# A change to a kernel

A Trainium2 kernel in raw Bass. Each change is traced through the code before it is run; then its result is given, and at the end why.

## The inputs

From the reference program:

~~~python
D_MODEL = 1024
BATCH = 1
SEQ = 512
DEPTH = 1
DEC_BATCH = 1
DEC_SEQ = 1024
PAST_LEN = 128
D_RNN = 1280
N_LRU_BLOCKS = 8
LRU_BLOCK = D_RNN // N_LRU_BLOCKS
LRU_C = 8.0
LRU_CONV_W = 4
LRU_CONV_PAD = (2, 1)
HEAD_DIM = 128
N_HEADS = D_MODEL // HEAD_DIM
N_KV_HEADS = 2
GROUP = N_HEADS // N_KV_HEADS
WINDOW = 128
BLOCK = 128
N_BUCKETS = 32
MAX_DISTANCE = 128
Q_DIM = N_HEADS * HEAD_DIM
KV_DIM = N_KV_HEADS * HEAD_DIM
D_FF = 3 * D_MODEL
FFN_CONV_W = 3
FFN_CONV_PAD = (1, 1)
ALPHA = (2.0 * DEPTH) ** 0.25
BETA = (8.0 * DEPTH) ** -0.25
LN_EPS = 1e-5
NEG_INF = -1e30
SPLIT_SIZES = (D_RNN, D_RNN, Q_DIM, KV_DIM, KV_DIM, D_MODEL, D_MODEL)
SPLIT_IDX = tuple(sum(SPLIT_SIZES[:i + 1]) for i in range(len(SPLIT_SIZES) - 1))
D_IN = sum(SPLIT_SIZES)
V_OFF = 2 * D_RNN + Q_DIM + KV_DIM
kernel_name = "hybrid_rglru_swa_encoder"
~~~

The reference program's inputs, by name, type and shape:

~~~text
x_prompt: float32 [1, 512, 1024]
x_sample: float32 [1, 1024, 1024]
rel_table: float32 [32, 8]
w_in: float32 [1, 1024, 6144]
b_in: float32 [1, 6144]
w_lru_conv: float32 [1, 4, 1280]
b_lru_conv: float32 [1, 1280]
w_rg_a: float32 [1, 2, 8, 160, 160]
b_rg_a: float32 [1, 2, 8, 160]
w_rg_x: float32 [1, 2, 8, 160, 160]
b_rg_x: float32 [1, 2, 8, 160]
lru_lambda: float32 [1, 2, 1280]
w_lru_out: float32 [1, 1280, 1024]
attn_sink: float32 [1, 8]
w_attn_out: float32 [1, 1024, 1024]
w_o: float32 [1, 1024, 1024]
b_o: float32 [1, 1024]
ln1_g: float32 [1, 1024]
ln1_b: float32 [1, 1024]
w_up: float32 [1, 1024, 6144]
b_up: float32 [1, 6144]
w_ffn_conv: float32 [1, 3, 6144]
b_ffn_conv: float32 [1, 6144]
w_down: float32 [1, 3072, 1024]
b_down: float32 [1, 1024]
ln2_g: float32 [1, 1024]
ln2_b: float32 [1, 1024]
~~~

## The kernel

This version passes the check below. Parts that the changes do not touch are left out, as marked.

~~~python
import math
from contextlib import ExitStack, contextmanager
import numpy as np
import concourse.bass as bass
from concourse import mybir
F32 = mybir.dt.float32
F32R = mybir.dt.float32r
ALU = mybir.AluOpType
ACT = mybir.ActivationFunctionType
P = 128
D_MODEL = 1024
KD = D_MODEL // P
# ... lines 13 to 15 left out
REST = BLOCK_CH - P
HALF = P // REST
# ... lines 18 to 20 left out
GROUP = HEADS // KV
D_FF = 3 * D_MODEL
FT = D_FF // P
FG = 4
NG = FT // FG
CH = 512
SLAB = RT * P
GATEW = BLOCK_CH * 4
BAND = 3 * P
# ... lines 30 to 32 left out
EPS = 1e-5
NEG = -1e30
SEQS = (1024, 512)
NAMES = ("x_sample", "x_prompt")
TMAX = max(SEQS)
# ... lines 38 to 46 left out
EARLY = 4
# ... lines 48 to 63 left out
SLOT = UP_SLOT + DOWN_SLOT
# ... lines 65 to 90 left out
def build(nc, A, out):
    ctx = ExitStack()
    with ctx:
# ... lines 94 to 106 left out
        small = place("small", [P, 240])
        raw = [place(f"raw{i}", [P, SLAB]) for i in range(2)]
# ... lines 109 to 112 left out
        gs = place("gs", [96, GATEW], F32R)
# ... lines 114 to 130 left out
        X = [wide, narrow]
# ... lines 132 to 138 left out
        sig = [place(f"sig{i}", [P, TMAX]) for i in range(4)]
# ... lines 140 to 142 left out
        sig_rest = place("sig_rest", [P, TMAX])
# ... lines 144 to 160 left out
        bias = place("bias", [P, GROUP, BAND])
# ... lines 162 to 180 left out
        acc = place("acc", [P, TMAX // P, D_MODEL])
        at_h = spot[0]
        HH = place("HH", [P, FG, TMAX], F32R)
        HL = place("HL", [P, FG, TMAX], F32R)
        at_v = spot[0]
        v_raw = place("v_raw", [P, TMAX + 2])
# ... lines 187 to 192 stand in the diff
        part(at_v)
        g2 = place("g2", [P, D_MODEL])
        part(at_v + 2 * TMAX * 4)
        b2 = place("b2", [P, D_MODEL])
        part(at_h + 3 * TMAX * 4)
        g1_row = place("g1_row", [P, D_MODEL])
# ... lines 199 to 212 left out
        ps = ctx.enter_context(nc.psum_tensor("ps", [P, 8, CH], F32))
# ... lines 214 to 223 left out
        z_dram = [scratch(f"z_dram{q}", (KD, P, T)) for q, T in enumerate(SEQS)]
        def sem(name):
            return ctx.enter_context(nc.semaphore(name))
        class PerSeq:
            every = []
            def __init__(self, name):
                self.sem = sem(name)
# ... lines 231 to 236 stand in the diff
        w_saved = [sem(f"w_saved{i}") for i in range(5)]
        wo_saved = sem("wo_saved")
        gs_saved = sem("gs_saved")
        w_landed = [sem(f"w_landed{i}") for i in range(13)]
        split_done = sem("split_done")
        pool_step = sem("pool_step")
        slab_done = sem("slab_done")
        consts_in = sem("consts_in")
        consts_ready = sem("consts_ready")
        rel_mm = sem("rel_mm")
        rel_evac = sem("rel_evac")
        rel_stored = sem("rel_stored")
        exp_lam = sem("exp_lam")
        dve_step = sem("dve_step")
        act_step = sem("act_step")
        phase_end = sem("phase_end")
        x_landed = [sem(f"x_landed{i}") for i in range(KD // 2)]
# ... lines 254 to 275 stand in the diff
        qkv_split = PerSeq("qkv_split")
        bias_in = PerSeq("bias_in")
# ... lines 278 to 297 left out
        prod_taken = PerSeq("prod_taken")
        mix_split = PerSeq("mix_split")
# ... lines 300 to 311 left out
        up_evac = PerSeq("up_evac")
        conv_done = PerSeq("conv_done")
        gelu_done = PerSeq("gelu_done")
        h_split = PerSeq("h_split")
# ... lines 316 to 322 stand in the diff
        def ln_stat(t):
            return small[:, sm + 8 * t:sm + 8 * t + 8]
# ... lines 325 to 327 left out
        class Order:
            def __init__(self, eng, s):
                self.eng, self.sem, self.count, self.turns = eng, s, 0, 0
            def __call__(self, ins):
                self.count += 1
                ins.then_inc(self.sem, 1)
                self.eng.wait_ge(self.sem, self.turns + self.count)
            @contextmanager
            def loop(self, n, per):
                before = self.count
                with self.eng.Fori(0, n) as i:
# ... lines 339 to 342 left out
                self.count = before + n * per
        def end_phase(eng, number, wait=True):
# ... lines 345 to 357 stand in the diff
            return 2 * T <= TMAX
        def side(buf, jj, T):
            at = (jj % 2) * T if is_short(T) else 0
            return buf[:, at:at + T]
        def side_user(h, jj, T):
            back = 2 if is_short(T) else 1
            k = HALF * h + jj - back
            return None if k < 0 else 5 * (k // HALF) + k % HALF
        REST_TILE = HALF
# ... lines 367 to 378 left out
        def feature_tile(h, jj):
            return BLOCKS + h if jj == REST_TILE else HALF * h + jj
        def behind_gates(h, jj):
            at = slab_at[("gates", h, jj)] + 1
            out = []
            while at < len(order_lru) and order_lru[at][0] != "gates":
                out.append(order_lru[at])
# ... lines 386 to 402 stand in the diff
        def square(d, T):
            if is_short(T):
                return sq[:, d * T:(d + 1) * T]
            return (sq, sig_rest)[d][:, 0:T]
        def store_y(eng, q, T, h, jj):
            tile, number = feature_tile(h, jj), 5 * h + jj
            eng.wait_ge(y_ready[q], number + 2)
            eng.dma_start(yh_dram[q][tile, :, :], tau[number % 2][1][:, 0:T]).then_inc(y_stored[q], 16)
            eng.dma_start(yl_dram[q][tile, :, :], tau[number % 2][0][:, 0:T]).then_inc(y_stored[q], 16)
        with nc.Block() as block:
            @block.sync
            def _(sp):
                def load(s, slot, src, width=D_MODEL):
                    sp.wait_ge(split_done, s + 1)
                    sp.dma_start(raw[slot][:, 0:width], src).then_inc(raw_in[slot], 16)
                def save(s, slot, width=D_MODEL):
                    sp.wait_ge(split_done, s + 3)
                    sp.dma_start(w_split[s, :, :, 0:width], slabs[0][slot][:, :, 0:width].bitcast(F32)).then_inc(
                        w_saved[slot] if slot < 5 else wo_saved, 16)
                def fetch(free, s, slot, width=D_MODEL):
                    sp.wait_ge(slab_done, free)
# ... lines 424 to 432 stand in the diff
                    if jj:
                        store_y(sp, q, T, h, jj - 1)
                T = SEQS[0]
                width_of = [GATEW if e[0] == "gates" else D_MODEL for e in order_lru]
                for n, (kind, h, jj) in enumerate(order_lru):
                    if kind == "gates":
                        load(n, n % 2, A["w_gate"][HALF * h + jj, :, :], GATEW)
                        sp.dma_start(gs_raw[:, :], A["w_gate_rest"][HALF * h + jj, :, :]).then_inc(stack_in, 16)
                    else:
                        load(n, n % 2, A["w_" + kind][feature_tile(h, jj), :, :])
                    if n >= 2:
                        save(n - 2, n % 2, width_of[n - 2])
                        if order_lru[n - 2][0] == "gates":
                            blk = HALF * order_lru[n - 2][1] + order_lru[n - 2][2]
                            sp.dma_start(gs_dram[blk, :, :], gs[:, :].bitcast(F32)).then_inc(gs_saved, 16)
# ... lines 448 to 450 left out
                def two_at_a_time(phase, array, width, width_ahead):
                    s0 = first_slab(0, phase)
                    for k in range(2):
                        load(s0 + k, k, array[k, :, :], width)
                        save(s0 + k - 2, k, width_ahead)
                        if phase == "attn" and order_lru[s0 + k - 2][0] == "gates":
                            sp.dma_start(gs_dram[blk, :, :], gs[:, :].bitcast(F32)).then_inc(gs_saved, 16)
# ... lines 458 to 525 left out
            def _(pool):
# ... lines 527 to 546 left out
                if True:
# ... lines 548 to 567 left out
                    for k in range(KD):
# ... lines 569 to 577 left out
                        pool.tensor_tensor(tail, raw[k % 2][:, 0:D_MODEL], head.bitcast(F32), ALU.subtract).then_inc(split_done, 1)
                        pool.wait_ge(split_done, s0 + k + 3)
                    s0 = first_slab(q, "mlp")
                    def split_mlp(s, n, landed, free, saves):
# ... lines 582 to 586 left out
                        pool.sem_inc(split_begun, 1)
                        order(pool.tensor_scalar(half(0, slot, 0)[:, 0:D_MODEL], raw[n % 2][:, 0:D_MODEL], 1.0, 1.0, ALU.mult, ALU.mult))
                        pool.tensor_tensor(half(0, slot, 1)[:, 0:D_MODEL], raw[n % 2][:, 0:D_MODEL],
                                           half(0, slot, 0)[:, 0:D_MODEL].bitcast(F32), ALU.subtract).then_inc(split_done, 1)
# ... lines 591 to 600 left out
                    with order.loop(NG - 1, 12) as i:
                        for n in range(12):
                            s = s0 + 12 + 12 * i + n
                            split_mlp(s, n, 16 * ((s0 + 12) // 2 + 6 * i + n // 2 + 1), s + 3 - slot_user(n),
                                      use(0, "mlp", n, i + 1) - 1)
                q, T = 1, SEQS[1]
                for k in range(KD):
                    x_q, head, tail = (z[:, k, 0:T] for z in (x_in[q], *X[q]))
# ... lines 609 to 614 stand in the diff
                def bank(group, c):
                    return ps[:, 2 * group + c, :]
                def product(group, T, nk, lhs, rhs, ready=None):
                    last = None
                    for k in range(nk):
                        if ready:
                            ready(k)
                        for n, (wl, xl) in enumerate(((0, 0), (0, 1), (1, 0))):
                            for c in chunks(T):
                                last = nc.tensor.matmul(bank(group, c), lhs(wl, k), rhs(xl, k, c),
# ... lines 625 to 633 left out
                def x_rhs(t, k, c):
                    return X[q][t][:, k, c * CH:(c + 1) * CH]
                def project(group, T, phase, n, nk=KD, rhs=x_rhs, ready=None, g=0):
# ... lines 637 to 644 stand in the diff
                            nc.tensor.matmul(ps[:, hd, :], rel_tab[:, hd * P:(hd + 1) * P], onehot[:, :],
                                             start=True, stop=True).then_inc(rel_mm, 1)
                        pe.wait_ge(rel_evac, HEADS)
                    s0 = first_slab(q, "lru")
                    def proj(e, ready=None):
                        p, n = proj_at[e], slab_at[e]
                        pe.wait_ge(proj_evac[q], p + 1)
                        project(p % 2, T, "lru", n, ready=ready)
                    def gates(h, jj):
                        n = slab_at[("gates", h, jj)]
                        blk = HALF * h + jj
                        slab_in(q, "lru", n)
                        if q:
                            pe.wait_ge(stack_in, 16 * (BLOCKS + blk + 1))
# ... lines 659 to 674 stand in the diff
                        if e[0] == "gates":
                            gates(e[1], e[2])
                        elif e == order_lru[0]:
                            proj(e, lambda k: pe.wait_ge(x_split, KD * q + k + 1))
                        else:
                            proj(e)
                    for m in range(EARLY):
# ... lines 682 to 690 stand in the diff
                    for kv in range(KV):
                        for n in range(EARLY if kv == 0 else 0, 6):
                            g = 6 * kv + n
# ... lines 694 to 707 left out
                        for t in range(nb):
                            last = nc.tensor.transpose(ps[:, 4 + t // 4, (t % 4) * P:(t % 4 + 1) * P],
                                                       qkv[(6 * kv + 5) % 2][:, t * P:(t + 1) * P], ident[:, :])
                        last.then_inc(v_turned[q], 1)
                        pe.wait_ge(qkv_split[q], 5 * (kv + 1))
                        pe.wait_ge(v_split[q], kv + 1)
                        def scores(n, heads):
                            lo, hi = max(0, n - 1), min(nb, n + 2)
                            blk = kv * nb + n
                            for hd in heads:
                                if GROUP * blk + hd >= 2:
                                    pe.wait_ge(scores_out[q], GROUP * blk + hd - 1)
                                for i, (a, b) in enumerate(((QH, KH), (QH, KL), (QL, KH))):
                                    last = nc.tensor.matmul(ps[:, hd % 2, 0:(hi - lo) * P], a[:, hd, n * P:(n + 1) * P],
                                                            b[:, lo * P:hi * P], start=(i == 0), stop=(i == 2))
                                last.then_inc(scores_full[q], 1)
                        def mixture_gates(n, side):
# ... lines 725 to 732 left out
                            for k in range(KD):
                                for i, (wl, xl) in enumerate(((0, 0), (0, 1), (1, 0))):
                                    last = nc.tensor.matmul(ps[:, 2 + side, :],
# ... lines 736 to 740 left out
                        def turn(n):
# ... lines 742 to 745 left out
                            for i in range(hi - lo):
                                if n:
                                    pe.wait_ge(pt_split[q], before)
                                for hd in range(GROUP):
                                    last = nc.tensor.transpose(ps[:, 4 + i, hd * P:(hd + 1) * P],
                                                               probs[blk % 2][:, hd, i * P:(i + 1) * P], ident[:, :])
                                last.then_inc(probs_turned[q], 1)
                        def mix_values(n):
# ... lines 754 to 758 left out
                            for i in range(hi - lo):
                                pe.wait_ge(pt_split[q], before + i + 1)
                                for j, (a, b) in enumerate(((VH, PTH), (VH, PTL), (VL, PTH))):
                                    last = nc.tensor.matmul(ps[:, 7, :], a[:, lo + i, :], b[:, i, :],
# ... lines 763 to 841 left out
                    def up_half(n, side):
# ... lines 843 to 846 left out
                        for k in range(KD):
# ... lines 848 to 852 left out
                            for i, (wl, xl) in enumerate(((0, 0), (0, 1), (1, 0))):
                                last = nc.tensor.matmul(dst, half(q, SLOT[n], wl)[:, k * P:(k + 1) * P],
# ... lines 855 to 857 left out
                    def down_part(g, tt, kk):
# ... lines 859 to 861 left out
                        for n, (wl, xl) in enumerate(((0, 0), (0, 1), (1, 0))):
                            for f in range(2):
                                last = nc.tensor.matmul(ps[:, 2 * pair + f, :], (HH, HL)[xl][:, kk, tt * P:(tt + 1) * P],
# ... lines 865 to 867 left out
                    def down(g, first):
                        for kk in range(FG):
                            for tt in range(first):
# ... lines 871 to 875 left out
                                last = down_part(g, tt, kk)
                                if tt == nt - 1:
                                    last.then_inc(slab_done, 1)
                                elif kk == FG - 1:
                                    last.then_inc(down_full[q], 1)
                        for tt in range(first, nt):
                            if tt >= 4:
                                pe.wait_ge(down_added[q], nt * g + tt - 2)
                            elif tt >= 2:
                                pe.wait_ge(up_evac[q], 8 * g + 7 + tt)
                            for kk in range(FG):
                                last = down_part(g, tt, kk)
                                if tt == nt - 1:
                                    last.then_inc(slab_done, 1)
                                elif kk == FG - 1:
                                    last.then_inc(down_full[q], 1)
# ... lines 892 to 904 left out
                    for n in range(2 * FG):
                        up(NG - 1, n)
                    down(NG - 1, nt // 4 + 1)
                    if q + 1 < len(SEQS):
                        q += 1
                        for n in range(AHEAD):
                            pe.wait_ge(down_added[q - 1], nt * NG + n)
# ... lines 912 to 924 stand in the diff
                                      A[f"xT{q}"][2 * i:2 * i + 2, :, :].rearrange("k p t -> p k t")).then_inc(x_landed[i], 16)
                def head_of_x(q, k):
                    act.wait_ge(x_landed[k // 2], 16 * (q + 1))
                    A1(X[q][0][:, k, 0:SEQS[q]], x_in[q][:, k, 0:SEQS[q]], ACT.Copy).then_inc(x_head_done, 1)
                act.dma_start(cols[:, :], A["cols"]).then_inc(consts_in, 16)
                act.dma_start(ident[:, :], A["ident"]).then_inc(consts_in, 16)
# ... lines 931 to 940 stand in the diff
                        for hd in range(HEADS):
                            act.wait_ge(rel_mm, hd + 1)
                            A1(rel_row[:, hd, :], ps[:, hd, :], ACT.Copy).then_inc(rel_evac, 1)
# ... lines 944 to 946 left out
                        A1(lam_t[1], lam_t[0], ACT.Exp, scale=-1.0).then_inc(exp_lam, 1)
                        for k in range(KD):
# ... lines 949 to 955 stand in the diff
                        A1(dst, psum(n % 2, T), func, bias=b).then_inc(proj_evac[q], 1)
                    def take_channels(h, jj):
                        e, k = ("u", h, jj), HALF * h + jj
                        tile, number = feature_tile(h, jj), channel_at[(h, jj)]
                        if number:
# ... lines 961 to 966 stand in the diff
                        elif k >= 2:
                            act.wait_ge(input_gated[q], 5 * ((k - 2) // HALF) + (k - 2) % HALF + 1)
                        A1((ur if jj == REST_TILE else u[jj % 2])[:, 0:T], u_raw[:, 0:T], ACT.Identity, scale=col("conv_w", tile),
                           bias=col("conv_b", tile)).then_inc(conv_begun[q], 1)
                    def take_gelu(h, jj):
                        last = 5 * (h - 1) + HALF if jj == REST_TILE else side_user(h, jj, T)
                        if last is not None and last >= 0:
                            act.wait_ge(y_ready[q], last + 2)
# ... lines 975 to 978 left out
                    def decays(h, jj, r):
                        n, tile = 5 * h + jj, feature_tile(h, jj)
                        for d in range(2):
                            act.wait_ge(y_stored[q], 32 * n)
                            A1(tau[n % 2][d][:, 0:T], r[d], ACT.Tanh, scale=decay_n[:, bass.ds(d * RT + tile, 1)]).then_inc(decay_done[q], 1)
                        for d in range(2):
                            act.wait_ge(decay_done[q], 6 * n + d + 1)
                            A1(r[d], r[d], ACT.Exp, scale=decay_p[:, bass.ds(d * RT + tile, 1)]).then_inc(decay_done[q], 1)
                        for d in range(2):
                            act.wait_ge(decay_done[q], 6 * n + d + 3)
                            if d and jj < REST_TILE and not is_short(T):
                                act.wait_ge(rest_moved[q], 64 * (HALF * h + jj + 2))
                            A1(square(d, T), r[d], ACT.Square).then_inc(decay_done[q], 1)
                    def roots(h, jj):
                        n = 5 * h + jj
                        for d in range(2):
                            act.wait_ge(q_ready[q], 2 * n + d + 1)
# ... lines 996 to 1003 stand in the diff
                        for jj in range(HALF):
                            blk = HALF * h + jj
                            last = side_user(h, jj, T)
                            for m in range(4):
# ... lines 1008 to 1021 stand in the diff
                            if h and jj == 0:
                                store_y(act, q, T, 0, REST_TILE)
                            roots(h, jj)
                            if jj < HALF - 1:
                                for e in behind_gates(h, jj):
                                    take(*e)
                        take("g", h, HALF - 1)
                        act.wait_ge(rest_moved[q], 64 * (HALF * h + HALF + 1))
# ... lines 1030 to 1033 left out
                        store_y(act, q, T, h, HALF - 1)
                        if h == 0:
                            take("u", 1, 1)
                            stack_rests(act, q, T, 1, 0)
# ... lines 1038 to 1043 stand in the diff
                    def mix_gate(m, slab, src):
                        act.wait_ge(slab_done, slab + 3)
                        if m >= 2:
                            act.wait_ge(mix_stored[m % 2][q], 16 * (m // 2))
                        A1(mix_out[m % 2][:, 0:T], src, ACT.Identity, bias=col("b_mix", m)).then_inc(mix_taken[q], 1)
# ... lines 1049 to 1051 left out
                    for kv in range(KV):
# ... lines 1053 to 1056 left out
                        for n in range(6):
                            g = 6 * kv + n
                            act.wait_ge(slab_done, s0 + KV_AT[kv] + n + 3)
                            group = n if g < EARLY else g % 2
# ... lines 1061 to 1065 left out
                            if n < GROUP:
                                A1(qkv[g % 2][:, 0:T], psum(group, T), ACT.Identity, scale=SCALE,
                                   bias=q_bias[:, GROUP * kv + n:GROUP * kv + n + 1]).then_inc(qkv_evac[q], 1)
                            else:
                                A1(qkv[g % 2][:, 0:T], psum(group, T), ACT.Identity,
                                   bias=col("b_qkv", 8 + 2 * (n - GROUP) + kv)).then_inc(qkv_evac[q], 1)
# ... lines 1072 to 1076 left out
                        def exps(n):
                            lo, hi = max(0, n - 1), min(nb, n + 2)
                            blk = kv * nb + n
                            stat = small[:, sm + 24 * (blk % 2):sm + 24 * (blk % 2) + 24]
                            act.wait_ge(shift_ready[q], blk + 1)
                            for hd in range(GROUP):
                                A1(probs[blk % 2][:, hd, 0:(hi - lo) * P], probs[blk % 2][:, hd, 0:(hi - lo) * P], ACT.Exp,
                                   bias=stat[:, 4 + hd:5 + hd], accum_out=stat[:, 8 + hd:9 + hd]).then_inc(act_step, 1)
# ... lines 1085 to 1172 left out
                    def normalise_token_tile(tt):
                        stat = ln_stat(tt % 4)
                        act.wait_ge(norm_ready[q], tt + 1)
                        A1(acc[:, tt, :], acc[:, tt, :], ACT.Identity, scale=stat[:, 3:4],
                           bias=stat[:, 4:5]).then_inc(normed[q], 1)
                    def take_back(half):
                        for k in range(KD):
# ... lines 1180 to 1183 left out
                            A1(x1[g % 2][:, 0:TH], ps[:, 4 + 2 * half + k % 2, 0:TH], ACT.Identity, scale=col("ln1_g", k),
                               bias=col("ln1_b", k)).then_inc(x1_made[q], 1)
                    for tt in range(nt):
# ... lines 1187 to 1191 left out
                        A1(ln_stat(tt % 4)[:, 2:3], ln_stat(tt % 4)[:, 1:2], ACT.Sqrt).then_inc(std_ready[q], 1)
# ... lines 1193 to 1199 left out
                    act.wait_ge(pads_clear[q], 6)
                    with act.Fori(0, NG) as g:
                        for n in range(FG):
                            for k, dst in enumerate((v_raw, g_raw)):
                                act.wait_ge(slab_done, s0 + 12 * g + 2 * n + k + 3)
                                act.wait_ge(conv_done[q], 2 * FG * g + 2 * n + k + 1)
                                A1(dst[:, 1:T + 1], psum(k, T), ACT.Identity,
                                   bias=col("b_up", FT * k + FG * g + n)).then_inc(up_evac[q], 1)
                            act.wait_ge(conv_done[q], 2 * FG * g + 2 * n + 4)
                            A1(g_conv[:, 0:T], g_conv[:, 0:T], ACT.Gelu_apprx_tanh).then_inc(gelu_done[q], 1)
                    act.dma_start(g2[:, :], A["ln2_g"].partition_broadcast(P)).then_inc(affine_in[q], 16)
                    if q + 1 < len(SEQS):
                        load_x(q + 1)
                    act.wait_ge(h_split[q], FG * NG)
                    act.dma_start(b2[:, :], A["ln2_b"].partition_broadcast(P)).then_inc(affine_in[q], 16)
                    if q + 1 < len(SEQS):
                        for k in range(KD):
# ... lines 1217 to 1237 stand in the diff
                V = nc.vector
                def psum(group, T):
                    return ps[:, 2 * group:2 * group + T // CH, :].rearrange("p a b -> p (a b)")
                def tell(ins, s, value):
                    ins.then_inc(s, 1)
                    dve.wait_ge(s, value)
                def log_sigmoid_of_lambda():
# ... lines 1245 to 1257 left out
                    order(V.scalar_tensor_tensor(out=t0, in0=t0, scalar=1.0, in1=s, op0=ALU.add, op1=ALU.mult))
                    order(V.tensor_scalar(t0, t0, -2.0, None, ALU.mult))
                    order(V.scalar_tensor_tensor(out=t0, in0=lam, scalar=0.0, in1=t0, op0=ALU.min, op1=ALU.add))
                    order(V.tensor_scalar(decay_p, t0, 8.0, None, ALU.mult))
                    order(V.tensor_scalar(decay_n, t0, -8.0, None, ALU.mult))
                def tail_of_x(q, k):
                    dve.wait_ge(x_head_done, KD * q + k + 1)
# ... lines 1265 to 1277 stand in the diff
                            tail_of_x(0, k)
                    s0 = first_slab(q, "lru")
                    tell(V.memset(u_raw[:, 0:2], 0.0), pads_clear[q], 1)
                    tell(V.memset(u_raw[:, T + 2:T + 4], 0.0), pads_clear[q], 2)
                    def convolve(h, jj):
                        number, tile = channel_at[(h, jj)], feature_tile(h, jj)
                        dst = ur if jj == REST_TILE else u[jj % 2]
                        dve.wait_ge(conv_begun[q], number + 1)
                        for k in range(1, 4):
                            ins = V.scalar_tensor_tensor(out=dst[:, 0:T], in0=u_raw[:, k:k + T], scalar=col("conv_w", RT * k + tile),
# ... lines 1288 to 1297 left out
                    def decay_steps(h, jj, r, i, chan):
# ... lines 1299 to 1301 left out
                        for d in range(2):
                            dve.wait_ge(decay_done[q], 6 * n + 5 + d)
# ... lines 1304 to 1306 left out
                    def recur(h, jj, r, i, gate):
                        n = 5 * h + jj
                        tau_j = [t[:, 0:T] for t in tau[n % 2]]
                        for d in range(2):
                            dve.wait_ge(root_done[q], 2 * n + d + 1)
# ... lines 1312 to 1315 left out
                        dve.wait_ge(proj_evac[q], proj_at[("g", h, jj)] + 3)
                        order(V.tensor_tensor(tau_j[0], tau_j[0], gate, ALU.mult))
                        dve.wait_ge(y_stored[q], 32 * (n + 1))
# ... lines 1319 to 1326 left out
                    for h in range(2):
                        for jj in range(HALF):
                            blk = HALF * h + jj
# ... lines 1330 to 1336 stand in the diff
                            if jj < HALF - 1 and blk + 2 < BLOCKS:
                                convolve((blk + 2) // HALF, (blk + 2) % HALF)
                        dve.wait_ge(rest_moved[q], 64 * (HALF * h + HALF + 1))
# ... lines 1340 to 1343 left out
                            split_channels(1, REST_TILE)
                        recur(h, REST_TILE, r_i[0:2], r_i[2:4], gelu_gr[:, 0:T])
# ... lines 1346 to 1351 stand in the diff
                            g = 6 * kv + n
                            hd, tl = (QH[:, n, 0:T], QL[:, n, 0:T]) if n < GROUP else (KH[:, 0:T], KL[:, 0:T])
# ... lines 1354 to 1357 left out
                            tell(V.tensor_tensor(tl, qkv[g % 2][:, 0:T], hd.bitcast(F32), ALU.subtract),
# ... lines 1359 to 1365 left out
                        def shift(n):
# ... lines 1367 to 1370 left out
                            stat = small[:, sm + 24 * (blk % 2):sm + 24 * (blk % 2) + 24]
# ... lines 1372 to 1383 left out
                        def normalise(n):
# ... lines 1385 to 1387 left out
                            stat = small[:, sm + 24 * (blk % 2):sm + 24 * (blk % 2) + 24]
# ... lines 1389 to 1437 left out
                    def statistics(src, stat, stats6, announce, value):
                        for half in range(2):
                            order(V.bn_stats(stats6[:, 6 * half:6 * half + 6], src[:, CH * half:CH * (half + 1)]))
                        order(V.bn_aggr(stat[:, 0:2], stats6))
                        tell(V.tensor_scalar(stat[:, 1:2], stat[:, 1:2], EPS, None, ALU.add), announce, value)
# ... lines 1443 to 1446 left out
                    stats6 = small[:, sm + 48:sm + 60]
# ... lines 1448 to 1495 left out
                    def pair(g, n):
                        for k, (src, dst) in enumerate(((v_raw, v_conv), (g_raw, g_conv))):
                            tile = FT * k + FG * g + n
                            dve.wait_ge(up_evac[q], 2 * FG * g + 2 * n + k + 3)
# ... lines 1500 to 1503 left out
                            tell(V.scalar_tensor_tensor(out=dst[:, 0:T], in0=src[:, 2:T + 2], scalar=col("fconv_w", 4 * FT + tile),
                                                        in1=dst[:, 0:T], op0=ALU.mult, op1=ALU.add),
                                 conv_done[q], 2 * FG * g + 2 * n + k + 3)
                        dve.wait_ge(gelu_done[q], FG * g + n + 1)
                        order(V.tensor_tensor(v_conv[:, 0:T], v_conv[:, 0:T], g_conv[:, 0:T], ALU.mult))
                        if n == 0:
                            dve.wait_ge(slab_done, s0 + 12 * g + 2)
# ... lines 1511 to 1522 stand in the diff
                        order(V.scalar_tensor_tensor(out=acc[:, tt, :], in0=acc[:, tt, :], scalar=ALPHA, in1=g1_row[:, :],
                                                     op0=ALU.mult, op1=ALU.mult))
                        order(V.tensor_tensor(acc[:, tt, :], acc[:, tt, :], down_row[:, :], ALU.add))
# ... lines 1526 to 1538 left out
                    with order.loop(NG - 2, FG * 6) as i:
                        for n in range(FG):
                            pair(i + 1, n)
                        for tt in range(nt):
                            add_down(i + 1, tt)
                    for n in range(FG):
                        pair(NG - 1, n)
# ... lines 1546 to 1560 stand in the diff
    return blocks // nb * pt_before(nb, nb) + pt_before(blocks % nb, nb)
def bucket_onehot():
    rel = np.arange(RELW) - 255
# ... lines 1564 to 1636 left out
~~~

## The check

Each version is built for the chip and then run in the instruction-level simulator with its race detector on. The run must end, and the outputs must be finite and agree with the reference within bounds. A version can fail by a data race, a semaphore race, a deadlock, NaN or inf, wrong values, a read of memory that it has not written, or a refusal by the build. The simulator fills memory that was never written with NaN and refuses most reads of bytes that still belong to an earlier tile.

## Change 1, to the kernel above

~~~diff
--- before.py
+++ after.py
@@ -187,6 +187,8 @@
         g_raw = place("g_raw", [P, TMAX + 2])
         v_conv = place("v_conv", [P, TMAX])
         g_conv = place("g_conv", [P, TMAX])
+        squares = g_conv
+        eps = small[:, 112:113]
         for i in range(2, 5):
             W.append(place(f"W{i}", [P, 2, D_MODEL], F32R))
         W += lanes
@@ -231,6 +233,8 @@
                 PerSeq.every.append(self.sem)
             def __getitem__(self, q):
                 return self.sem
+        def of_each(name):
+            return [sem(f"{name}_{q}") for q in range(len(SEQS))]
         raw_in = [sem(f"raw_in{i}") for i in range(2)]
         stack_in = sem("stack_in")
         split_begun = sem("split_begun")
@@ -254,22 +258,22 @@
         x_head_done = sem("x_head_done")
         x_split = sem("x_split")
         cleared = sem("cleared")
-        pads_clear = PerSeq("pads_clear")
-        proj_evac = PerSeq("proj_evac")
-        gate_full = PerSeq("gate_full")
-        gate_evac = PerSeq("gate_evac")
-        raw_read = PerSeq("raw_read")
-        u_split = PerSeq("u_split")
-        stack_moved = PerSeq("stack_moved")
-        rest_moved = PerSeq("rest_moved")
-        conv_begun = PerSeq("conv_begun")
-        input_gated = PerSeq("input_gated")
-        decay_done = PerSeq("decay_done")
-        q_ready = PerSeq("q_ready")
-        root_done = PerSeq("root_done")
-        scan_done = PerSeq("scan_done")
-        y_ready = PerSeq("y_ready")
-        y_stored = PerSeq("y_stored")
+        pads_clear = of_each("pads_clear")
+        proj_evac = of_each("proj_evac")
+        gate_full = of_each("gate_full")
+        gate_evac = of_each("gate_evac")
+        raw_read = of_each("raw_read")
+        u_split = of_each("u_split")
+        stack_moved = of_each("stack_moved")
+        rest_moved = of_each("rest_moved")
+        conv_begun = of_each("conv_begun")
+        input_gated = of_each("input_gated")
+        decay_done = of_each("decay_done")
+        q_ready = of_each("q_ready")
+        root_done = of_each("root_done")
+        scan_done = of_each("scan_done")
+        y_ready = of_each("y_ready")
+        y_stored = of_each("y_stored")
         mix_taken = PerSeq("mix_taken")
         mix_stored = [PerSeq(f"mix_stored{i}") for i in range(2)]
         qkv_evac = PerSeq("qkv_evac")
@@ -316,7 +320,7 @@
         down_full = PerSeq("down_full")
         down_added = PerSeq("down_added")
         affine_in = PerSeq("affine_in")
-        var2 = PerSeq("var2")
+        mean2 = PerSeq("mean2")
         std2 = PerSeq("std2")
         out_ready = PerSeq("out_ready")
         out_stored = [sem(f"out_stored{i}") for i in range(2)]
@@ -345,13 +349,6 @@
             eng.drain().then_inc(phase_end, 1)
             if wait:
                 eng.wait_ge(phase_end, 3 * number)
-        def between(eng, q, clears):
-            if clears:
-                for s in PerSeq.every:
-                    eng.sem_clear(s)
-                eng.sem_inc(cleared, 1)
-            eng.wait_ge(cleared, q)
-            eng.drain()
         def chunks(T):
             return range(T // CH)
         def is_short(T):
@@ -386,17 +383,21 @@
                 at += 1
             return out
         phases = ["lru", "attn", "mlp"]
-        def stored_early(q):
-            return sum(T // P - 2 for T in SEQS[:q + 1])
+        def out_before(q):
+            return sum(T // P // 2 for T in SEQS[:q])
         def end_of(q, phase):
             return q * len(phases) + phases.index(phase) + 1
+        def gate_banks(T):
+            return 4 if is_short(T) else 2
+        def gate_bank(i, T):
+            return 4 + i % 4 if is_short(T) else 4 + 2 * (i % 2)
         def stack_rests(eng, q, T, h, jj):
             eng.wait_ge(u_split[q], channel_at[(h, REST_TILE)] + 1)
             rows = slice(REST * jj, REST * (jj + 1))
             for n, src in enumerate((ur_head, ur_tail, ur_head)):
                 eng.dma_start(u_stack[REST * n:REST * (n + 1), 0:T].bitcast(F32), src[rows, 0:T].bitcast(F32)).then_inc(stack_moved[q], 16)
         def move_rest_gates(eng, q, T, h, jj):
-            eng.wait_ge(gate_evac[q], 5 * (HALF * h + jj + 1) + 2)
+            eng.wait_ge(gate_evac[q], 5 * (HALF * h + jj + 1) + gate_banks(T))
             for m in range(4):
                 eng.dma_start(sigr[m][REST * jj:REST * (jj + 1), 0:T],
                               sig_rest[REST * m:REST * (m + 1), 0:T]).then_inc(rest_moved[q], 16)
@@ -424,9 +425,6 @@
                     sp.dma_start(slabs[1][slot][:, :, 0:width].bitcast(F32), w_split[s, :, :, 0:width]).then_inc(w_landed[slot], 16)
                 def moves_of_block(q, T, h, jj):
                     if jj == 0:
-                        if q and h == 0:
-                            sp.wait_ge(cleared, q)
-                            sp.drain()
                         sp.wait_ge(y_ready[q], 5 * h + 1)
                     move_rest_gates(sp, q, T, h, jj)
                     stack_rests(sp, q, T, h, jj + 1)
@@ -609,6 +607,10 @@
                     pool.wait_ge(x_head_done, KD * q + k + 1)
                     pool.tensor_tensor(tail, x_q, head.bitcast(F32), ALU.subtract).then_inc(x_split, 1)
                     pool.wait_ge(x_split, KD * q + k + 1)
+                pool.wait_ge(phase_end, 3 * end_of(0, "mlp"))
+                for s in PerSeq.every:
+                    pool.sem_clear(s)
+                pool.sem_inc(cleared, 1)
             @block.tensor
             def _(pe):
                 pe.sem_inc(slab_done, 2)
@@ -637,8 +639,6 @@
                     slab_in(q, phase, n, g)
                     product(group, T, nk, slab_lhs(slot_of(q, phase, n)), rhs, ready).then_inc(slab_done, 1)
                 for q, T in enumerate(SEQS):
-                    if q:
-                        between(pe, q, False)
                     if q == 0:
                         pe.wait_ge(consts_in, 64)
                         for hd in range(HEADS):
@@ -659,16 +659,16 @@
                         pe.wait_ge(u_split[q], channel_at[(h, jj)] + 1)
                         pe.wait_ge(stack_moved[q], 48 * (blk + 1))
                         for m in range(5):
-                            group = 2 + (5 * blk + m) % 2
+                            first = gate_bank(5 * blk + m, T)
                             pe.wait_ge(gate_evac[q], 5 * blk + m + 1)
                             w = [half(q, slot_of(q, "lru", n), t) for t in range(2)]
                             ut = (u_head, u_tail)
                             for i, (wl, xl) in enumerate(((0, 0), (0, 1), (1, 0))):
                                 for c in chunks(T):
-                                    nc.tensor.matmul(bank(group, c), w[wl][:, m * P:(m + 1) * P],
+                                    nc.tensor.matmul(ps[:, first + c, :], w[wl][:, m * P:(m + 1) * P],
                                                      ut[xl][:, c * CH:(c + 1) * CH], start=(i == 0), stop=False)
                             for c in chunks(T):
-                                last = nc.tensor.matmul(bank(group, c), gs[:, m * P:(m + 1) * P],
+                                last = nc.tensor.matmul(ps[:, first + c, :], gs[:, m * P:(m + 1) * P],
                                                         u_stack[:, c * CH:(c + 1) * CH], start=False, stop=True)
                             last.then_inc(gate_full[q] if m < 4 else slab_done, 1)
                     for e in order_lru[AHEAD if q else 0:]:
@@ -682,9 +682,12 @@
                         if m < 2:
                             pe.wait_ge(proj_evac[q], 20 + m + 1)
                         else:
-                            pe.wait_ge(gate_evac[q], 40 + m - 2 + 1)
+                            pe.wait_ge(gate_evac[q], 41 if m == 2 else 40 + gate_banks(T) - 1 if is_short(T) else 42)
                         project(m, T, "attn", m)
                     end_phase(pe, end_of(q, "lru"))
+                    if q:
+                        pe.wait_ge(cleared, 1)
+                        pe.drain()
                     s0 = first_slab(q, "attn")
                     nb = T // P
                     per_block = 2 // len(chunks(T))
@@ -912,13 +915,16 @@
                             project(n, SEQS[q], "lru", n,
                                     ready=lambda k: pe.wait_ge(x_split, KD * q + k + 1))
                         q -= 1
-                    end_phase(pe, end_of(q, "mlp"))
+                    end_phase(pe, end_of(q, "mlp"), wait=False)
             @block.scalar
             def _(act):
                 order = Order(act, act_step)
                 A1 = nc.scalar.activation
                 def psum(group, T):
                     return ps[:, 2 * group:2 * group + T // CH, :].rearrange("p a b -> p (a b)")
+                def gate_psum(i, T):
+                    first = gate_bank(i, T)
+                    return ps[:, first:first + T // CH, :].rearrange("p a b -> p (a b)")
                 def load_x(q):
                     for i in range(KD // 2):
                         act.dma_start(x_in[q][:, 2 * i:2 * i + 2, 0:SEQS[q]],
@@ -931,10 +937,7 @@
                 act.dma_start(onehot[:, :], A["onehot"]).then_inc(consts_in, 16)
                 act.dma_start(rel_tab[:, :], A["rel_tab"]).then_inc(consts_in, 16)
                 for q, T in enumerate(SEQS):
-                    if q:
-                        between(act, q, True)
-                    for s, n in ((proj_evac, 2), (gate_evac, 2), (rest_moved, 64), (y_stored, 32),
-                                 (up_evac, 2)):
+                    for s, n in ((proj_evac, 2), (gate_evac, gate_banks(T)), (rest_moved, 64), (y_stored, 32)):
                         act.sem_inc(s[q], n)
                     if q == 0:
                         load_x(0)
@@ -949,7 +952,6 @@
                             head_of_x(0, k)
                         act.wait_ge(rel_stored, 16)
                     s0 = first_slab(q, "lru")
-                    act.wait_ge(pads_clear[q], 2)
                     def take_projection(e, dst, func, b):
                         n = proj_at[e]
                         act.wait_ge(slab_done, s0 + slab_at[e] + 3)
@@ -961,6 +963,8 @@
                             act.wait_ge(raw_read[q], number)
                         take_projection(e, u_raw[:, 2:T + 2], ACT.Identity, col("b_u", tile))
                         act.wait_ge(proj_evac[q], proj_at[e] + 3)
+                        if number == 0:
+                            act.wait_ge(pads_clear[q], 2)
                         if jj == REST_TILE:
                             if h:
                                 act.wait_ge(input_gated[q], 5)
@@ -996,8 +1000,6 @@
                             A1(tau[n % 2][d][:, 0:T], tau[n % 2][d][:, 0:T], ACT.Sqrt).then_inc(root_done[q], 1)
                     take("u", 0, REST_TILE)
                     take("u", 0, 0)
-                    if q:
-                        act.wait_ge(out_stored[1], 16 * 2 * q)
                     stack_rests(act, q, T, 0, 0)
                     take("u", 0, 1)
                     for h in range(2):
@@ -1008,14 +1010,15 @@
                                 act.wait_ge(gate_full[q], 4 * blk + m + 1)
                                 if last is not None:
                                     act.wait_ge(scan_done[q], 2 * last + 4)
-                                A1(side(sig[m], jj, T), psum(2 + (5 * blk + m) % 2, T), ACT.Sigmoid,
+                                A1(side(sig[m], jj, T), gate_psum(5 * blk + m, T), ACT.Sigmoid,
                                    bias=col("b_gate", 8 * m + blk)).then_inc(gate_evac[q], 1)
                             act.wait_ge(slab_done, s0 + slab_at[("gates", h, jj)] + 3)
                             act.wait_ge(rest_moved[q], 64 * (blk + 1))
-                            A1(sig_rest[:, 0:T], psum(2 + (5 * blk + 4) % 2, T), ACT.Sigmoid,
+                            A1(sig_rest[:, 0:T], gate_psum(5 * blk + 4, T), ACT.Sigmoid,
                                bias=col("b_gate_rest", blk)).then_inc(gate_evac[q], 1)
                             if jj == HALF - 1:
                                 move_rest_gates(act, q, T, h, jj)
+                            act.wait_ge(gate_evac[q], 5 * blk + 2 + gate_banks(T))
                             decays(h, jj, [side(r, jj, T) for r in sig[0:2]])
                             if jj == HALF - 1:
                                 store_y(act, q, T, h, jj - 1)
@@ -1038,6 +1041,10 @@
                     store_y(act, q, T, 1, REST_TILE)
                     act.wait_ge(y_stored[q], 32 * (RT + 1))
                     end_phase(act, end_of(q, "lru"))
+                    if q:
+                        act.wait_ge(cleared, 1)
+                        act.drain()
+                    act.sem_inc(up_evac[q], 2)
                     s0 = first_slab(q, "attn")
                     nb = T // P
                     per_block = 2 // len(chunks(T))
@@ -1217,21 +1224,22 @@
                             head_of_x(q + 1, k)
                     def store_out(tt):
                         act.wait_ge(out_ready[q], tt + 1)
-                        act.dma_start(out[q][tt * P:(tt + 1) * P, :], acc[:, tt, :]).then_inc(out_stored[tt >= nt - 2], 16)
+                        act.dma_start(out[q][tt * P:(tt + 1) * P, :], raw[tt % 2][:, 0:D_MODEL]).then_inc(out_stored[tt % 2], 16)
                     for tt in range(nt):
                         stat = small[:, sm + 8 * (tt % 2):sm + 8 * (tt % 2) + 8]
-                        act.wait_ge(var2[q], tt + 1)
-                        A1(stat[:, 2:3], stat[:, 1:2], ACT.Sqrt).then_inc(std2[q], 1)
+                        act.wait_ge(mean2[q], tt + 1)
+                        order(A1(squares[:, :], acc[:, tt, :], ACT.Square, bias=stat[:, 1:2], accum_out=stat[:, 4:5]))
+                        A1(stat[:, 2:3], stat[:, 4:5], ACT.Sqrt, scale=1.0 / D_MODEL, bias=eps).then_inc(std2[q], 1)
                         if tt:
                             store_out(tt - 1)
                     store_out(nt - 1)
-                    act.wait_ge(out_stored[0], 16 * (stored_early(q)))
+                    if q + 1 == len(SEQS):
+                        for k in range(2):
+                            act.wait_ge(out_stored[k], 16 * (out_before(q) + nt // 2))
                     if q == 0:
                         for slot in range(2, 5):
                             act.wait_ge(w_saved[slot], 16 * TOTAL[0][slot])
-                    if q + 1 == len(SEQS):
-                        act.wait_ge(out_stored[1], 16 * 2 * (q + 1))
-                    end_phase(act, end_of(q, "mlp"))
+                    end_phase(act, end_of(q, "mlp"), wait=False)
             @block.vector
             def _(dve):
                 order = Order(dve, dve_step)
@@ -1265,13 +1273,11 @@
                     tell(V.tensor_tensor(X[q][1][:, k, 0:SEQS[q]], x_in[q][:, k, 0:SEQS[q]], X[q][0][:, k, 0:SEQS[q]].bitcast(F32),
                                          ALU.subtract), x_split, KD * q + k + 1)
                 for q, T in enumerate(SEQS):
-                    if q:
-                        between(dve, q, False)
-                    for s, n in ((scan_done, 2), (y_ready, 1), (prod_taken, 2), (mix_split, 2),
-                                 (conv_done, 2), (down_added, 1)):
+                    for s, n in ((scan_done, 2), (y_ready, 1)):
                         dve.sem_inc(s[q], n)
                     if q == 0:
                         dve.wait_ge(consts_in, 64)
+                        order(V.memset(eps, EPS))
                         log_sigmoid_of_lambda()
                         order(V.tensor_scalar(q_bias, cols[:, COLS["b_qkv"]:COLS["b_qkv"] + HEADS], SCALE, None, ALU.mult))
                         for k in range(KD):
@@ -1330,7 +1336,7 @@
                             if blk < BLOCKS - 1:
                                 dve.wait_ge(slab_done, s0 + slab_at[("gates", h, jj)] + 3)
                                 split_channels((blk + 1) // HALF, (blk + 1) % HALF)
-                            dve.wait_ge(gate_evac[q], 5 * blk + 4 + 2)
+                            dve.wait_ge(gate_evac[q], 5 * blk + 5 + gate_banks(T) - 1)
                             r_i = [side(z, jj, T) for z in sig]
                             decay_steps(h, jj, r_i[0:2], r_i[2:4], u[jj % 2])
                             recur(h, jj, r_i[0:2], r_i[2:4], side(gelu_g, jj, T))
@@ -1346,6 +1352,11 @@
                         if h == 0:
                             convolve(1, 1)
                     end_phase(dve, end_of(q, "lru"))
+                    if q:
+                        dve.wait_ge(cleared, 1)
+                        dve.drain()
+                    for s, n in ((prod_taken, 2), (mix_split, 2), (conv_done, 2), (down_added, 1)):
+                        dve.sem_inc(s[q], n)
                     nb = T // P
                     for kv in range(KV):
                         for n in range(5):
@@ -1511,12 +1522,14 @@
                         order(V.tensor_copy(HH[:, n, 0:T], v_conv[:, 0:T]))
                         tell(V.tensor_tensor(HL[:, n, 0:T], v_conv[:, 0:T], HH[:, n, 0:T].bitcast(F32), ALU.subtract),
                              h_split[q], FG * g + n + 1)
-                    def add_down(g, tt):
-                        bank = 2 * ((tt + 2) % 4)
+                    def wait_down(g, tt):
                         if tt < nt - 1:
                             dve.wait_ge(down_full[q], (nt - 1) * g + tt + 1)
                         else:
                             dve.wait_ge(slab_done, s0 + 12 * g + 14)
+                    def add_down(g, tt):
+                        bank = 2 * ((tt + 2) % 4)
+                        wait_down(g, tt)
                         tell(V.tensor_tensor(acc[:, tt, :], ps[:, bank:bank + 2, :].rearrange("p a b -> p (a b)"), acc[:, tt, :], ALU.add),
                              down_added[q], nt * g + tt + 2)
                     def start_sum(tt):
@@ -1546,15 +1559,20 @@
                     dve.wait_ge(affine_in[q], 32)
                     for tt in range(nt):
                         stat = small[:, sm + 8 * (tt % 2):sm + 8 * (tt % 2) + 8]
-                        row = acc[:, tt, :]
-                        add_down(NG - 1, tt)
-                        statistics(row, stat, stats6, var2[q], tt + 1)
-                        order(V.scalar_tensor_tensor(out=row, in0=row, scalar=stat[:, 0:1], in1=g2[:, :], op0=ALU.subtract, op1=ALU.mult))
+                        row = raw[tt % 2][:, 0:D_MODEL]
+                        bank = 2 * ((tt + 2) % 4)
+                        wait_down(NG - 1, tt)
+                        tell(V.tensor_tensor_reduce(out=acc[:, tt, :], in0=ps[:, bank:bank + 2, :].rearrange("p a b -> p (a b)"),
+                                                    in1=acc[:, tt, :], scale=1.0, scalar=0.0, op0=ALU.add, op1=ALU.add,
+                                                    accum_out=stat[:, 0:1]), down_added[q], nt * (NG - 1) + tt + 2)
+                        tell(V.tensor_scalar(stat[:, 1:2], stat[:, 0:1], -1.0 / D_MODEL, None, ALU.mult), mean2[q], tt + 1)
+                        dve.wait_ge(out_stored[tt % 2], 16 * (out_before(q) + tt // 2))
+                        order(V.scalar_tensor_tensor(out=row, in0=acc[:, tt, :], scalar=stat[:, 1:2], in1=g2[:, :], op0=ALU.add, op1=ALU.mult))
                         dve.wait_ge(std2[q], tt + 1)
                         order(V.reciprocal(stat[:, 3:4], stat[:, 2:3]))
                         tell(V.scalar_tensor_tensor(out=row, in0=row, scalar=stat[:, 3:4], in1=b2[:, :], op0=ALU.mult, op1=ALU.add),
                              out_ready[q], tt + 1)
-                    end_phase(dve, end_of(q, "mlp"))
+                    end_phase(dve, end_of(q, "mlp"), wait=False)
 def pt_before(n, nb):
     return sum(min(nb, i + 2) - max(0, i - 1) for i in range(n))
 def pt_count(blocks, nb):
~~~

### Trace

1. Hunks in diff order.
   - `squares = g_conv` and `eps = small[:, 112:113]` are named.
   - `of_each` gives sixteen LRU semaphores a separate one per sequence, outside `PerSeq.every`.
   - `var2` becomes `mean2`, and `between` is removed.
   - `out_before`, `gate_banks` and `gate_bank` are added. `move_rest_gates` changes its count, and SP loses its `cleared` wait.
   - Pool clears after `phase_end` 9.
   - PE gate banks and early projection waits change. PE, ACT and DVE wait for `cleared` after the LRU end, and mlp ends take `wait=False`.
   - ACT moves the `up_evac` seed and the `pads_clear` wait, uses `gate_psum`, and adds a `gate_evac` wait.
   - The tail stores from `raw`, takes the variance by Square with accumulation, and DVE uses `tensor_tensor_reduce`.

2. Gate banks, T=512. Gate i = 5*blk+m uses bank 4+i%4, and `gate_evac` is seeded with 4.
   - PE waits for i+1. For i=0 to 3 the seed suffices. For i=4, 5 means one evacuation, gate 0 in bank 4. For i=39, 40 means 36 evacuations, so gate 35 in bank 7 is out.
   - T=1024: the seed is 2 and the banks are 4+2*(i%2) plus c. Waiting for i+1 gives i-1 evacuations, the last being gate i-2, same pair. It agrees.

3. Does an early attention projection meet a gate still being read?
   - Short: m=2 writes bank 4, whose last gate is 36. It needs 37+4 = 41, as written. m=3 writes bank 6, whose last gate is 38. It needs 39+4 = 43, and `40 + gate_banks(T) - 1` is 43.
   - Long: gate 38 gives 41 and gate 39 gives 42.
   - ACT reads and PE writes of a bank are therefore ordered, as the Trainium skill's PSUM page demands per bank.

4. Does a reader of `sig` now run early? With two banks, the rest gate's `slab_done` implied earlier evacuations; with four it implies only gate 0 of the block.
   - `act.wait_ge(gate_evac[q], 5 * blk + 2 + gate_banks(T))` covers `sig[0]` and `sig[1]` before `decays`.
   - DVE waits for 5*blk+4+seed, four gates. The long value is 5*blk+6, equal to the old one.
   - `move_rest_gates` waits for five per block plus the seed. These all close.

5. No barrier now stands between mlp 0 and LRU 1. Does PE write PSUM too soon?
   - Its projections ahead wait for `down_added` at nt*NG+n. The tail tells nt*(NG-1)+tt+2: tile 6 gives nt*NG (bank 0), tile 7 gives nt*NG+1 (bank 2). Project groups 0 and 1 use banks 0 and 2.
   - Further projections wait for `proj_evac[1]`, seeded by ACT only after `store_out(nt - 1)` waited for `out_ready` 8. Gate banks 4 to 7 wait for `gate_evac[1]`, seeded there too.

6. Can counts mix? `phase_end` 9 needs three from each engine. A fourth from PE needs `gate_evac[1]`, from ACT needs DVE's sequence 1 results, and from DVE needs ACT's, so each comes after the others' third. The LRU 1 end waits for 12, all three at four. No other combination reaches either value.

7. Does Pool clear a semaphore in use? It waits for 9 after every engine's `drain`. LRU semaphores are not in the list. Seeds for `prod_taken`, `mix_split`, `conv_done` and `down_added` come after DVE waits for `cleared`, and `up_evac` after ACT does. PE waits for `cleared` before attention. `mean2`, `std2` and `affine_in` are consumed before the drain. SP's later `PerSeq` uses, if any, are in left-out lines.

8. `pads_clear` moves behind the write of `u_raw[:, 2:T + 2]`. The pads are 0:2 and T+2:T+4, disjoint from it, and the wait precedes the first read `u_raw[:, 0:T]`. The mlp wait for 6 is 2+4 in each sequence's own semaphore.

9. `raw` as output staging. Who used it last? Pool's `split_mlp` in sequence 0; its subtract increments `split_done`, PE's matmuls of the last group use those slabs, and DVE waits for `down_full` or `slab_done`. Rows are 1024 of SLAB 1280.
   - tt=0 waits for 0, tt=2 for 16 (tile 0), tt=7 for 48 (tile 5). In sequence 1 `out_before` is 4: tt=0 waits for 64, tt=3 for 80. The end waits for 16*(4+2) = 96 on each, the total.
   - Cycle? At tile t, DVE needs the store of t-2, which ACT issues after Sqrt t-1 and `out_ready` t-1. DVE has passed both. None.

10. Statistics. The accumulator gives the row sum in column 0; column 1 is -sum/1024. Square with that bias sums (x-mean)^2 in column 4. Sqrt with scale 1/1024 and `eps` gives the deviation. The row is (x-mean)*g2, then times the reciprocal plus b2.
    - `order`, `tell`, `mean2` and `std2` separate each pair. Columns 0 to 4 fit the 8-wide stat, and reuse at tt+2 follows `std2` of tt+1.
    - `exps` increments `act_step` directly; how the ACT counter accounts for that is left out.
    - DVE has one PSUM input, which the Trainium skill's PSUM page allows.

11. `squares` memory. The last `pair` multiplies from `g_conv` under `order`, before `mean2`. b2 begins at 2*TMAX*4 and g_conv starts at least 16 bytes past b2's end. The placement of X[1] and of `sm` against column 112 is left out. `eps` is set by DVE at q=0, long before ACT reads it.

12. Removed `out_stored[1]` wait before `stack_rests`: stores no longer read `acc`. Its last readers are ACT's Square and DVE, both ahead of ACT's `u_split[1]` wait.

13. ACT's `w_saved` wait no longer holds DVE back, which may clear the `u_raw` pads in sequence 1 while a save of W2 to W4 reads. Whether `u_raw` shares their bytes is left out. Other DVE writes of LRU 1 follow `conv_begun[1]`, after ACT's wait.

14. No printed line shows a fault. The riskiest access is the first LRU 1 work without the barrier, closed by ACT's `out_ready` wait and the per-sequence seeds; the unseen layout in steps 11 and 13 carries the remaining risk. The forecast is a pass.

Verdict before the run: it passes the check (chance of passing: 68 in 100).

### Result

The version passed the check. It also gave the right result on a Trainium2 chip.

## Why change 1 passed

A near version failed with a data race:

~~~text
RaceCondition: Single-core race (core 0)
READ(u_raw_68) without proper synchronization with prior op WRITE(u_raw_68) which is DVE instruction #31, but this READ is only synchronized with DVE instructions through #30.
Prior Instruction I-15305 : DVE Memset wait:S[x_split]>=8 out=[dt.float32@u_raw_68_set:[[1028, 128], [1, 2]]] mode=Const constant=0  update:S[pads_clear_0]++1
[cut]
~~~

From that version to this one:

~~~diff
--- before.py
+++ after.py
@@ -688,4 +688,5 @@
                     if q:
                         pe.wait_ge(cleared, 1)
+                        pe.drain()
                     s0 = first_slab(q, "attn")
                     nb = T // P
@@ -963,4 +964,6 @@
                         take_projection(e, u_raw[:, 2:T + 2], ACT.Identity, col("b_u", tile))
                         act.wait_ge(proj_evac[q], proj_at[e] + 3)
+                        if number == 0:
+                            act.wait_ge(pads_clear[q], 2)
                         if jj == REST_TILE:
                             if h:
@@ -1016,4 +1019,5 @@
                             if jj == HALF - 1:
                                 move_rest_gates(act, q, T, h, jj)
+                            act.wait_ge(gate_evac[q], 5 * blk + 2 + gate_banks(T))
                             decays(h, jj, [side(r, jj, T) for r in sig[0:2]])
                             if jj == HALF - 1:
@@ -1040,4 +1044,5 @@
                     if q:
                         act.wait_ge(cleared, 1)
+                        act.drain()
                     act.sem_inc(up_evac[q], 2)
                     s0 = first_slab(q, "attn")
@@ -1350,4 +1355,5 @@
                     if q:
                         dve.wait_ge(cleared, 1)
+                        dve.drain()
                     for s, n in ((prod_taken, 2), (mix_split, 2), (conv_done, 2), (down_added, 1)):
                         dve.sem_inc(s[q], n)
~~~

The easiest break is the `u_raw` pads. The old `act.wait_ge(pads_clear[q], 2)` stood before all LRU work. The change moves it into `take_channels`, under `if number == 0:`, after the projection has been written to `u_raw[:, 2:T + 2]` and before ACT reads `u_raw[:, 0:T]`. The written columns miss the pads `0:2` and `T + 2:T + 4`, so the later wait suffices. Its value 2 covers both memsets.

The near version lacks that wait. Its message names a read of `u_raw` against the DVE memset, instruction #31, which updates `pads_clear_0`. It waits for `x_split>=8`, so it is the first memset, of `u_raw[:, 0:2]`. The reader is not named; likely it is ACT's first Identity over `u_raw[:, 0:T]`. Projections wait on `x_split`, and ACT waits on `slab_done`, which orders ACT behind the last `tail_of_x` but not behind the memset. That fits "only synchronized with DVE instructions through #30".

The deciding rule comes from the code and message: slab order says nothing about a later DVE write. The Trainium skill's overview agrees that engines synchronise only through semaphores. That run says nothing of the bank counts.

The trace in hindsight. Step 8 decided the case: it found the moved `pads_clear` wait ahead of the first read of the pads, the very spot where the near version raced. Steps 2 to 4 closed the four-bank rotation (41 and 43 short, 41 and 42 long).



The pass settles, for the simulator, the `sm` placement against column 112 and the X[1] placement in step 11, the `act_step` count in step 10, SP's semaphore uses in step 7 and the `w_saved` doubt in step 13; each had rested on left-out lines. The correct result on a Trainium2 chip is a separate observation.

To carry over. When a start-of-phase wait is moved later or a barrier is dropped, check that each padding memset by another engine is still awaited before the first read that spans the padding; a wait on the projection that fills the middle does not cover a memset issued later than the work that the projection waited for.
